# A change to a kernel

A Trainium2 kernel in Tile. Each change is traced through the code before it is run; then its result is given, and at the end why.

## The inputs

From the reference program:

~~~python
D_MODEL = 1024
BATCH = 1
SEQ = 512
DEPTH = 2
CTX_LEN = 256
GRID_W = 64
SGU_HEADS = 4
SGU_HEAD_DIM = 64
SGU_W = SGU_HEADS * SGU_HEAD_DIM
CHUNK = 128
FNET_GROUPS = 4
FNET_GROUP_DIM = 64
FNET_W = FNET_GROUPS * FNET_GROUP_DIM
MLA_HEADS = 4
QK_NOPE_DIM = 128
QK_ROPE_DIM = 64
QK_DIM = QK_NOPE_DIM + QK_ROPE_DIM
V_DIM = 128
Q_LORA = 256
KV_LORA = 128
MLA_W = MLA_HEADS * V_DIM
Q_BLOCK = 128
ROPE_THETA = 10000.0
OFF_U = 0
OFF_V = OFF_U + SGU_W
OFF_F = OFF_V + SGU_W
OFF_Q = OFF_F + FNET_W
OFF_KV = OFF_Q + Q_LORA
OFF_KR = OFF_KV + KV_LORA
IN_W = OFF_KR + QK_ROPE_DIM
MIX_W = SGU_W + FNET_W + MLA_W
N_EXPERTS = 16
EC_FACTOR = 2
D_EXPERT = 512
EPS = 1e-6
kernel_name = "hybrid_dit_sgu_fnet_mla_ecmoe"
_drawn_inputs = setup_inputs
def setup_inputs(seed: int = 0) -> dict:
    key = jax.random.key(seed)
    ks = jax.random.split(key, 22)
    def nrm(k, shape, scale):
        return jax.random.normal(k, shape, jnp.float32) * scale
    return {
        "x": nrm(ks[0], (BATCH, SEQ, D_MODEL), 1.0),
        "c": nrm(ks[1], (BATCH, D_MODEL), 1.0),
        "ctx": nrm(ks[2], (BATCH, CTX_LEN, D_MODEL), 1.0),
        "c_ctx": nrm(ks[3], (D_MODEL,), 1.0),
        "w_ada": nrm(ks[4], (DEPTH, D_MODEL, 6 * D_MODEL), 0.5 * D_MODEL ** -0.5),
        "b_ada": nrm(ks[5], (DEPTH, 6 * D_MODEL), 0.01),
        "w_in": nrm(ks[6], (DEPTH, D_MODEL, IN_W), D_MODEL ** -0.5),
        "sgu_norm": 1.0 + nrm(ks[7], (DEPTH, SGU_W), 0.01),
        "w_sgu": nrm(ks[8], (DEPTH, SGU_HEADS, CHUNK, CHUNK), CHUNK ** -0.5),
        "b_sgu": 1.0 + nrm(ks[9], (DEPTH, SGU_HEADS, CHUNK), 0.01),
        "q_lora_norm": 1.0 + nrm(ks[10], (DEPTH, Q_LORA), 0.01),
        "w_uq": nrm(ks[11], (DEPTH, Q_LORA, MLA_HEADS * QK_DIM), Q_LORA ** -0.5),
        "kv_lora_norm": 1.0 + nrm(ks[12], (DEPTH, KV_LORA), 0.01),
        "w_ukv": nrm(ks[13], (DEPTH, KV_LORA, MLA_HEADS * (QK_NOPE_DIM + V_DIM)), KV_LORA ** -0.5),
        "q_norm": 1.0 + nrm(ks[14], (DEPTH, QK_DIM), 0.01),
        "k_norm": 1.0 + nrm(ks[15], (DEPTH, QK_DIM), 0.01),
        "w_out": nrm(ks[16], (DEPTH, MIX_W, D_MODEL), MIX_W ** -0.5),
        "w_router": nrm(ks[17], (DEPTH, D_MODEL, N_EXPERTS), D_MODEL ** -0.5),
        "w_gate": nrm(ks[18], (DEPTH, N_EXPERTS, D_MODEL, D_EXPERT), D_MODEL ** -0.5),
        "w_up": nrm(ks[19], (DEPTH, N_EXPERTS, D_MODEL, D_EXPERT), D_MODEL ** -0.5),
        "w_down": nrm(ks[20], (DEPTH, N_EXPERTS, D_EXPERT, D_MODEL), D_EXPERT ** -0.5),
    }
def setup_inputs(seed=0):
    import zlib
    import numpy as np
    out = dict(_drawn_inputs(seed))
    spreads = {}
    factors = {'ctx': 4.679,
     'b_ada': 4.495,
     'sgu_norm': 8.0,
     'b_sgu': 8.0,
     'q_lora_norm': 8.0,
     'kv_lora_norm': 8.0,
     'q_norm': 8.0,
     'k_norm': 8.0}
    for name, (base, spread) in spreads.items():
        noise = np.random.default_rng([zlib.crc32(name.encode()), seed]).standard_normal(out[name].shape)
        drawn = base * np.exp(spread * noise) if base else spread * noise
        out[name] = __import__('jax').numpy.asarray(drawn.astype(out[name].dtype))
    for name, factor in factors.items():
        out[name] = (out[name] * factor).astype(out[name].dtype)
    return out
~~~

## The kernel

This version passes the check below. Parts that the changes do not touch are left out, as marked.

~~~python
import math
from contextlib import ExitStack
import numpy as np
import concourse.bass as bass
import concourse.tile as tile
from concourse import mybir
from concourse.masks import make_identity
from concourse._compat import with_exitstack
F32 = mybir.dt.float32
F32R = mybir.dt.float32r
BF16 = mybir.dt.bfloat16
I32 = mybir.dt.int32
U32 = mybir.dt.uint32
AF = mybir.ActivationFunctionType
OP = mybir.AluOpType
AX = mybir.AxisListType
# ... lines 17 to 25 left out
NT2 = 7
FG2 = (3, 7)
FH = 1
PG = lambda l, p, a: p
AW = lambda l, p, a: a
A1 = lambda l, p, a: a if l else p
RP = {"W2": PG, "W3": AW, "four": AW, "Wuq": AW, "Wo": PG}
OV1 = 4
# ... lines 34 to 40 stand in the diff
FK = 2
@with_exitstack
def tile_hybrid_dit(ctx: ExitStack, tc: tile.TileContext, I: dict, out: bass.AP, mark=lambda s: None):
    nc = tc.nc
    D = 1024
    LT, CT = 4, 2
    NE = 16
    act, dve, pool, pe = nc.scalar, nc.vector, nc.gpsimd, nc.tensor
    cst = ctx.enter_context(tc.tile_pool(name="cst", bufs=1))
    pgp = ctx.enter_context(tc.tile_pool(name="pgp", bufs=NPG))
    wk = ctx.enter_context(tc.tile_pool(name="wk", bufs=2))
    st = ctx.enter_context(tc.tile_pool(name="st", bufs=4))
    ps = ctx.enter_context(tc.tile_pool(name="ps", bufs=1, space=PSUM))
    dr = ctx.enter_context(tc.tile_pool(name="dr", bufs=1, space=DRAM))
    uid = [0]
    def nm(s):
        uid[0] += 1
        return f"{s}{uid[0]}"
    def page(dt=F32):
        return pgp.tile([128, PGW], dt, tag="pg", name=nm("pg"), bufs=NPG)
    def awp(dt=F32):
        return pgp.tile([128, PGW], dt, tag="aw", name=nm("aw"), bufs=NAW)
    def psA():
        return ps.tile([128, 1024], F32, tag="A", name=nm("A"), bufs=2)
    def psB():
        return ps.tile([128, 512], F32, tag="B", name=nm("B"), bufs=4)
    def t4(dt=F32):
        return wk.tile([128, 1024], dt, tag="t4", name=nm("t4"), bufs=NT4)
# ... lines 69 to 75 stand in the diff
        return ap.bitcast(F32)
    def copy(o, i, **k):
        act.activation(o, i, AF.Copy, **k)
    def sub(eng, lo, full, hi):
        eng.tensor_tensor(lo, full, f(hi), op=OP.subtract)
# ... lines 81 to 88 stand in the diff
        mm(o, a[1], b[0], False, last)
    def rms(o, ss, n):
        pool.tensor_scalar(o, ss, 1.0 / n, EPS, op0=OP.mult, op1=OP.add)
        e = mhalf[:, :o.shape[-1]]
        if len(o.shape) == 3:
            e = mhalf[:, :1].unsqueeze(1).to_broadcast(list(o.shape))
        pool.tensor_tensor(o, o, e, op=OP.pow)
    def sumsq(acc, src):
        j = t2(BF16) if src.shape[-1] <= 512 else wk.tile([128, 1024], BF16, tag="t2", name=nm("t2"), bufs=NT2)
        act.activation(j[:, :src.shape[-1]], src, AF.Square, accum_out=acc)
# ... lines 99 to 108 left out
    dve.tensor_tensor(sel, ident[:, 0:16], ident[:, 32:48], op=OP.add)
    dve.tensor_tensor(sel, sel, ident[:, 64:80], op=OP.add)
    dve.tensor_tensor(sel, sel, ident[:, 96:112], op=OP.add)
    ccol = cst.tile([128, 2, 8], F32, name="ccol")
    ld(ccol[:, 0, :], I["c"].rearrange("o (p j) -> p (o j)", j=8))
    ld(ccol[:, 1, :], I["c_ctx"].rearrange("(p j) -> p j", j=8))
    cT = cst.tile([128, 8, 32], F32, name="cT")
    pool.memset(cT, 0.0)
    act.activation(cT[:, :, 0:2].rearrange("p j s -> p s j"), ccol, AF.Silu)
    cols = {}
    rows = {}
    mod1 = {}
    mod2 = {}
    adps = {}
    def ada_load(l, hf, u, w):
        v = I["w_ada"][l].rearrange("(p j) n -> p j n", j=8)[:, 2 * u:2 * u + 2]
        for c in range(2):
# ... lines 126 to 139 stand in the diff
            mod1[l] = cst.tile([128, 2, 32], F32, tag="mod1", name=f"mod1_{l}", bufs=2)
            mod2[l] = cst.tile([128, 2, 16], F32, tag="mod2", name=f"mod2_{l}", bufs=2)
        m = mod1[l]
        a = t2()
        copy(a[:, 0:256], p[:, 0:256])
        t = psB()
        for x in range(2):
            pe.transpose(t[:, x * 128:(x + 1) * 128], a[:, x * 128:(x + 1) * 128], ident)
        tv = t[:, 0:256].rearrange("p (b c r w) -> p b c r w", b=2, c=2, r=2)
        def part(v, c):
            return v.rearrange("p (c h r b) -> p c h b r", c=2, h=2, r=2)[:, c, hf]
        for s in range(2):
            for c in range(2):
                dve.tensor_tensor(part(m[:, s, 0:16], c), tv[:, :, c, :, s], part(cols[l][:, 7:23], c), op=OP.add)
        dve.tensor_scalar(m[:, :, 8 + 4 * hf:12 + 4 * hf], m[:, :, 8 + 4 * hf:12 + 4 * hf], 1.0, None, op0=OP.add)
    def ada_unit(l, g, j):
        if j == 0:
            adps[l, g] = psB()
        p = adps[l, g]
        w = awp()
        ld(w[:, 0:2048], I["w_ada"][l].rearrange("(p j) n -> p j n", j=8)[:, j, g * 2048:(g + 1) * 2048])
        for q in range(4):
            mm(p[32 * q:32 * q + 32, :], cT[:, j, :], w[:, q * 512:(q + 1) * 512], j == 0, j == 7)
# ... lines 163 to 165 left out
    def ada_finish(l, g):
        p = adps[l, g]
        a = t2()
        copy(a, p)
        m = mod1[l]
        t = psB()
# ... lines 172 to 176 left out
        for s in range(2):
            dve.tensor_tensor(m[:, s, o:o + 8].rearrange("p (j q) -> p q j", j=2), tv[:, :, js[0]:js[1], s], bv,
                              op=OP.add)
        m = mod2[l]
        for kh in range(2):
            t = psB()
            for k in range(4):
                for h in range(2):
                    mm(t[64 * h:64 * h + 64, k * 128:(k + 1) * 128], a[:, 4 * kh + k::8], ident, True, True)
            tv = t.rearrange("p (k j w) -> p k j w", k=4, j=4)
            for h in range(2):
                o = (0 if g == 1 else 8) + 4 * kh
                dst = m[64 * h:64 * h + 64, :, o:o + 4]
                j = (2 if g == 1 else 0) + h
                bv = cols[l][64 * h:64 * h + 64, 55 + 8 * (g - 1) + 4 * kh:59 + 8 * (g - 1) + 4 * kh]
                dve.tensor_tensor(dst.rearrange("p s k -> p k s"), tv[64 * h:64 * h + 64, :, j, 0:2],
                                  bv.unsqueeze(2).to_broadcast([64, 4, 2]), op=OP.add)
        if g == 2:
            dve.tensor_scalar(m[:, :, 8:16], m[:, :, 8:16], 1.0, None, op0=OP.add)
    def gate_b(g, l, which, s):
        for h in range(2):
            p = psB()
            for k in range(4):
                c = 16 + 8 * (which - 1) + 4 * h + k
                pe.transpose(p[:, k * 128:(k + 1) * 128], mod1[l][:, s, c:c + 1].to_broadcast([128, 128]), ident)
            if h:
                dve.tensor_copy(g[:, 512:1024], p)
            else:
                copy(g[:, 0:512], p)
# ... lines 206 to 214 left out
    def after(a, b):
        tc.add_manual_dep(a.ins, b.ins.name, mybir.DependencyInfo(mybir.DependencyClass.Sync,
                                                                  mybir.DependencyReason.DATA), reason="order")
# ... lines 218 to 224 left out
    def fill(n):
        for _ in range(min(n, len(queue))):
            mark("+ada")
            queue.pop(0)()
            mark("-ada")
# ... lines 230 to 238 left out
    def load_rows(l, r, kn):
        def src(o, n):
            return bass.AP(tensor=I["rowp"].tensor, offset=I["rowp"].offset + l * 640 + o, ap=[[0, 128], [1, n]])
        ld(r, src(0, 512))
        ld(kn, src(512, 128))
        rows[l] = r
    def load_w(src, c0, n, scale=None, later=None, rp=page):
        K = src.shape[0] // 128
        kk = max(1, 2048 // n)
        W = []
        v = src.rearrange("(k p) n -> p k n", p=128)
        for i, k0 in enumerate(range(0, K, kk)):
            m = min(kk, K - k0)
            raw, hi, lo = rp(), page(F32R), page(F32R)
            rv = raw[:, 0:m * n].rearrange("p (k n) -> p k n", k=m)
            hm = m if later is None else m // 2
            for j in range(0, m, hm):
                ld(rv[:, j:j + hm], v[:, k0 + j:k0 + j + hm, c0:c0 + n])
            def fin(i=i, k0=k0, m=m, hi=hi, lo=lo, raw=raw, rv=rv):
                if scale is not None:
                    for j in range(m):
                        dve.tensor_scalar(rv[:, j], rv[:, j], scale[:, k0 + j:k0 + j + 1], None, op0=OP.mult)
                copy(hi[:, 0:m * n], raw[:, 0:m * n])
                sub(pool if i % 2 else dve, lo[:, 0:m * n], raw[:, 0:m * n], hi[:, 0:m * n])
            def part(j, eng, m=m, hi=hi, lo=lo, raw=raw):
                c = slice(j * n, (j + m // 2) * n)
                copy(hi[:, c], raw[:, c])
                sub(eng, lo[:, c], raw[:, c], hi[:, c])
            if later is None:
                fin()
            else:
                later.append(lambda p=part: p(0, dve))
                later.append(lambda p=part, m=m: p(m // 2, pool))
            for j in range(m):
                W.append((hi[:, j * n:(j + 1) * n], lo[:, j * n:(j + 1) * n]))
        return W
    def proj_k(o, H, L, a, W, k, K):
        mm3(o, (H[k][:, a * 128:(a + 1) * 128], L[k][:, a * 128:(a + 1) * 128]), W[k], k == 0, k == K - 1)
    def proj(o, H, L, a, W, fl=()):
        for k in range(len(W)):
            proj_k(o, H, L, a, W, k, len(W))
            if k in fl:
                fill(1)
    def steps(n, *stages):
        S = len(stages)
        def one(i):
            for z in range(S):
                if 0 <= i - z < n:
                    stages[z](i - z)
        return [lambda i=i: one(i) for i in range(n + S - 1)]
# ... lines 289 to 293 left out
        for _, i, j in todo:
            chains[i][j]()
    def rope(tab, src, a, dst, nh):
# ... lines 297 to 305 left out
        dve.tensor_tensor(dst, src, cs.unsqueeze(1).to_broadcast([128, nh, 64]), op=OP.mult)
        dve.tensor_tensor(dst, dst, b[:, 0:64 * nh].rearrange("p (h e) -> p h e", h=nh), op=OP.add)
    def layer(l):
        last = l == 1
        win = I["w_in"][l]
# ... lines 311 to 313 left out
        mark("ln1")
        def ln1_load(s):
            n = CT if s else LT
            src = (c_d if s else x_d) if l == 0 else (xc_d if s else None)
            pgs = [page()[:, 0:2048].rearrange("p (a d) -> p a d", a=2) for _ in range(n // 2)]
            for a in range(n):
                if src is not None:
                    ld(pgs[a // 2][:, a % 2], src[a * 128:(a + 1) * 128, :])
            return pgs
        def ln1(s, pgs):
            n = CT if s else LT
            ss, r = small(4), small(4)
            for a in range(n):
                xa = xi = pgs[a // 2][:, a % 2]
                if l and s == 0:
                    xi = xres[a // 2][:, a % 2]
                sumsq(ss[:, a:a + 1], xi)
                rms(r[:, a:a + 1], ss[:, a:a + 1], D)
                dve.tensor_scalar(xa, xi, r[:, a:a + 1], None, op0=OP.mult)
        w1f = []
        if l == 0:
            load_cols(0)
            xl = ln1_load(0)
            wa = [ada_load(0, 0, u, page()) for u in range(4)]
            W1 = load_w(win, 768, 448, later=w1f)
            wb = [ada_load(0, 1, u, page()) for u in range(4)]
            xcx = ln1_load(1)
            ln1(0, xl)
            mark("+ada")
            for u in range(4):
                ada_half(0, 0, u, wa[u])
            mark("-ada")
            load_cols(1)
        else:
            W1 = load_w(win, 768, 448)
            xl, xcx = ln1_load(0), ln1_load(1)
            ln1(0, xl)
            ln1(1, xcx)
        mark("ht")
        HS = {}
        raws = {}
        pgl, pgc = page(), page()
        rope_t = pgc[:, 1024:1536].rearrange("p (c a d) -> p c a d", c=2, a=4)
        krs = pgc[:, 1536:1920].rearrange("p (i e) -> p i e", i=6)
        def ht_step(s, pgs, hi, lo, i):
            n = CT if s else LT
            w = n * 128
            g = 4 // n
            m = mod1[l]
            t = psB()
            for z in range(g):
                k = i * g + z
                for a in range(n):
                    pe.transpose(t[:, z * w + a * 128:z * w + (a + 1) * 128],
                                 pgs[a // 2][:, a % 2, k * 128:(k + 1) * 128], ident)
            for z in range(g):
                k = i * g + z
                kk = 2048 // w
                o = (k % kk) * w
                h_, l_ = hi[k // kk][:, o:o + w], lo[k // kk][:, o:o + w]
                src = t[:, z * w:(z + 1) * w]
                act.activation(h_, src, AF.Identity, scale=m[:, s, 8 + k:9 + k], bias=m[:, s, k:k + 1])
                u = t2()
                dve.tensor_scalar(u[:, :w], src, m[:, s, 8 + k:9 + k], m[:, s, k:k + 1], op0=OP.mult, op1=OP.add)
                sub(pool if k % 2 else dve, l_, u[:, :w], h_)
# ... lines 379 to 470 stand in the diff
            i = 2 * j
            act.activation(upv[:, i:i + 2], tv[:, :, 0:256], AF.Gelu_apprx_tanh)
            act.activation(vv, tv[:, :, 256:512], AF.Gelu_apprx_tanh)
            for z in range(2):
                sumsq(sv[:, i + z:i + z + 1], vv[:, z])
            rms(rv[:, i:i + 2], sv[:, i:i + 2], 256)
            for z in range(2):
# ... lines 478 to 483 stand in the diff
        flv = flo[:, 0:1536].rearrange("p (i e) -> p i e", i=6)
        for j in range(npair):
            s, a0 = (0, 2 * j) if j < 2 else (1, 0)
            t = psB()
            for z in range(2):
                proj(t[:, z * 256:(z + 1) * 256], HS[s][0], HS[s][1], a0 + z, W3)
                fill(FG3)
            i = 2 * j
            split(t.rearrange("p (z e) -> p z e", z=2), fhv[:, i:i + 2], flv[:, i:i + 2])
        mark("cT")
        rq, rkv = small(8), small(8)
        cTp = {}
        kvpg = page(F32R)
        for s in (0, 1):
            n = CT if s else LT
            w = n * 128
            q_too = not (last and s)
# ... lines 501 to 503 left out
            for a in range(n):
                i = a + 4 * s
                d = raws[s, a]
                if q_too:
                    dve.tensor_scalar(d[:, 0:256], d[:, 0:256], rq[:, i:i + 1], None, op0=OP.mult)
                dve.tensor_scalar(d[:, 256:384], d[:, 256:384], rkv[:, i:i + 1], None, op0=OP.mult)
            def tpose(ft, hi, lo):
                t = psB()
                for a in range(n):
                    pe.transpose(t[:, a * 128:(a + 1) * 128], raws[s, a][:, ft * 128:(ft + 1) * 128], ident)
                split(t[:, 0:w], hi, lo)
                cTp[s, ft] = (hi, lo)
            if q_too:
                qpg = page(F32R)
# ... lines 518 to 521 left out
        after(dve.tensor_tensor(rows[l][:, 256:384], rows[l][:, 256:384], pgc[:, 1920:2048], op=OP.mult), g1_end)
        raw = krs[:, 0:6]
        pool.tensor_tensor(raw, raw, rows[l][:, 448:512].unsqueeze(1).to_broadcast([128, 6, 64]), op=OP.mult)
        kb = t2()[:, 0:256].rearrange("p (a c z i) -> p a c z i", a=4, c=2, z=2)
        kv5 = krs[:, 0:4].rearrange("p a (c z i) -> p a c z i", c=2, z=2)
        sn5 = rope_t[:, 1].rearrange("p a (c z i) -> p a c z i", c=2, z=2)
        for z in range(2):
            for c in range(2):
                pool.tensor_tensor(kb[:, :, c, z], kv5[:, :, c, 1 - z], sn5[:, :, c, z], op=OP.mult)
        dve.tensor_tensor(krs[:, 0:4], krs[:, 0:4], rope_t[:, 0], op=OP.mult)
        dve.tensor_tensor(kv5, kv5, kb, op=OP.add)
# ... lines 533 to 536 left out
        def ypages(s, k0, k1):
            n = CT if s else LT
            w = n * 128
            per = 1024 // w
            for k in range(k0, k1):
                if (k - k0) % per == 0:
                    p = page(F32R)
                o = ((k - k0) % per) * 2 * w
                yT[s, k] = (p[:, o:o + w], p[:, o + w:o + 2 * w])
        mark("sgu")
        ni = 4 if last else 6
        wsr = t2()
# ... lines 549 to 614 left out
        for s in streams:
            def mk(s=s):
# ... lines 617 to 671 left out
        def q_post(i):
# ... lines 673 to 680 left out
            dst = qr[:, 0:256] if s == 0 else q[:, 512:768]
# ... lines 682 to 783 left out
        def att_p(n):
            s, h, a = units[n]
            t = aS[n]
            W = 256 if s else 768
# ... lines 788 to 865 left out
        WT = {}
# ... lines 867 to 874 left out
        def wout_stages(s):
            n = CT if s else LT
            w = n * 128
            src = c_d if s else x_d
            C = WT[s] = dict(ss=small(8), r=small(4))
            g = g1p[:, s * 1024:(s + 1) * 1024]
            ys = ([yT[s, k][0] for k in range(8)], [yT[s, k][1] for k in range(8)])
            C["aff"] = t2()
            if l == 0 and s == 0:
                for z in range(2):
                    xres[z] = page()[:, 0:2048].rearrange("p (a d) -> p a d", a=2)
                for a in range(LT):
                    ld(xres[a // 2][:, a % 2], src[a * 128:(a + 1) * 128, :])
            if s:
                xc = page()[:, 0:2048].rearrange("p (a d) -> p a d", a=2)
                for a in range(n):
                    ld(xc[:, a], src[a * 128:(a + 1) * 128, :])
            for a in range(n):
                C["x", a] = xc[:, a] if s else xres[a // 2][:, a % 2]
            def w_mm(a, h):
                t = C["t", a, h] = psA()[:, 0:512]
                proj(t, ys[0], ys[1], a, Wo[h])
            def w_add(a, h):
                xt, t = C["x", a], C["t", a, h]
                hs = slice(h * 512, (h + 1) * 512)
                u = t2()
                dve.tensor_tensor(u, t, g[:, hs], op=OP.mult)
                dve.tensor_tensor(xt[:, hs], xt[:, hs], u, op=OP.add)
                act.activation(t2()[:, 0:512], xt[:, hs], AF.Square, scale=1.0 / 32,
                               accum_out=C["ss"][:, 2 * a + h:2 * a + h + 1])
            def w_post(a):
# ... lines 906 to 911 left out
                pool.tensor_scalar(r, ss[:, 0:1], ss[:, 1:2], EPS, op0=OP.add, op1=OP.add)
                pool.tensor_tensor(r, r, mhalf[:, 0:1], op=OP.pow)
                dve.tensor_scalar(u, xt, r, None, op0=OP.mult)
                pool.dma_start(xr_d[s][a * 128:(a + 1) * 128, :], u)
            def w_t(a):
                t = [psB(), psB()]
# ... lines 918 to 921 left out
            def w_r(a):
                hT = C["h", a]
                t = psB()
                for k in range(8):
                    mm(t[32 * (k % 4):32 * (k % 4) + 32, 384:512], wr[:, k, :], hT[:, k * 128:(k + 1) * 128],
                       k < 4, k >= 4)
                lgs = t2()[:, 0:128]
                copy(lgs, t[:, 384:512])
                lg = t[:, 0:16]
                mm(lg, lgs, sel, True, True)
                mx, sm, af = small(1), small(1), small(16)
                dve.reduce_max(mx, lg, axis=AX.X)
                dve.tensor_scalar(mx, mx, -1.0, None, op0=OP.mult)
                act.activation(af, lg, AF.Exp, bias=mx, accum_out=sm)
                dve.reciprocal(sm, sm)
                dve.tensor_scalar(af, af, sm, None, op0=OP.mult)
                pe.transpose(t[0:16, 128:256], af, ident)
# ... lines 939 to 964 stand in the diff
            gc = cst.tile([128, 16], F32, tag=f"gc{s}", name=nm("gc"), bufs=1)
            for o in (0, 16):
                dve.tensor_copy(gc[0:64, o // 2:o // 2 + 8], t[0:64, o:o + 16:2])
                dve.tensor_copy(gc[64:128, o // 2:o // 2 + 8], t[64:128, o + 1:o + 16:2])
            ig = cst.tile([64, 16], I32, tag=f"ig{s}", name=nm("ig"), bufs=1)
            dve.tensor_copy(ig, t[0:64, 16:32])
            sc = ig
            if s:
                sc = cst.tile([64, 16], I32, tag="isc", name=nm("isc"), bufs=1)
                dve.tensor_scalar(sc, t[0:64, 16:32], 2.0, hcol, op0=OP.mult, op1=OP.add)
            R[s] = (gc, ig, sc)
        Wt = {}
        M = {}
        def wpages(names, p, kt):
            kk = kt // 2
            n = 2048 // kk
            for z in range(2):
                for name, i in ((name, i) for name in names for i in range(2)):
                    g = awp() if (kt == 4 and z == 1) else page()
                    wload(g[:, 0:2048], I[name][l, 2 * p + i].rearrange("(p k) n -> p (k n)", k=kt)
# ... lines 985 to 987 left out
        def loads_gu(p):
            if p < 8:
                mark("moe")
                wpages(("w_gate", "w_up"), p, 8)
        def loads_d(p):
            if p < 8:
                mark("moe")
                wpages(("w_down",), p, 4)
        xc2 = xc_d.rearrange("n (h d) -> (n h) d", h=2)
        def prep(s, p):
            ig = R[s][1]
            xg = t4()
            if s == 0:
                for i in range(2):
                    e = 2 * p + i
                    pool.indirect_dma_start(out=xg[64 * i:64 * i + 64], out_offset=None, in_=xr_d[0],
                                            in_offset=bass.IndirectOffsetOnAxis(ap=ig[:, e:e + 1], axis=0))
            else:
                for i in range(4):
                    e = 2 * p + i
                    pool.indirect_dma_start(out=xg[32 * i:32 * i + 32], out_offset=None, in_=xr_d[1],
                                            in_offset=bass.IndirectOffsetOnAxis(ap=ig[0:32, e:e + 1], axis=0))
            M["xg", s, p] = xg
        def prep_t(s, p):
            xg = M["xg", s, p]
            t = [psB(), psB()]
# ... lines 1014 to 1020 left out
        def gu(s, p):
            xs = M["xs", s, p]
            if s == 0:
                t = psA()
                for z, name in enumerate(("w_gate", "w_up")):
                    for k in range(8):
                        for i in range(2):
                            mm(t[64 * i:64 * i + 64, z * 512:(z + 1) * 512],
                               xs[:, k * 128 + 64 * i:k * 128 + 64 * i + 64], Wt[name, p, i, k], k == 0, k == 7)
                hd = t2()
                act.activation(hd, t[:, 0:512], AF.Silu)
                dve.tensor_tensor(hd, hd, t[:, 512:1024], op=OP.mult)
            else:
                t = psB()
                for k in range(8):
                    for q in range(4):
                        i = q % 2
                        b = k * 128 + 64 * (p % 2) + 32 * i
                        mm(t[32 * q:32 * q + 32], xs[:, b:b + 32], Wt["w_up" if q >= 2 else "w_gate", p, i, k],
                           k == 0, k == 7)
                hd = t2()
                act.activation(hd[64:128], t[0:64], AF.Silu)
                dve.tensor_tensor(hd[64:128], hd[64:128], t[64:128], op=OP.mult)
            M["hd", s, p] = hd
        def th_(s, p):
            hd = M["hd", s, p]
            t = psB()
            r = slice(64, 128) if s else slice(0, 128)
            w = 64 if s else 128
            for k in range(4):
                pe.transpose(t[:, k * w:(k + 1) * w], hd[r, k::4], ident[r, r])
            hT = t2()
            copy(hT[:, 0:4 * w], t[:, 0:4 * w])
            M["hT", s, p] = hT
        def dn(s, p):
            hT = M["hT", s, p]
            gc, ig, sc = R[s]
            t = psB() if s else psA()
            if s == 0:
                for k in range(4):
                    for h in range(2):
                        for i in range(2):
                            mm(t[64 * i:64 * i + 64, h * 512:(h + 1) * 512],
                               hT[:, k * 128 + 64 * i:k * 128 + 64 * i + 64],
                               Wt["w_down", p, i, k][:, h * 512:(h + 1) * 512], k == 0, k == 3)
                yh, yl = t4(F32R), t4(F32R)
                for h in range(2):
                    hs = slice(h * 512, (h + 1) * 512)
                    dve.scalar_tensor_tensor(t[:, hs], t[:, hs], gc[:, p:p + 1], gb[:, hs], op0=OP.mult, op1=OP.mult)
                copy(yh, t)
                sub(dve, yl, t, yh)
                oh = t2(F32R)
                dve.tensor_scalar(oh, iota, gc[:, 8 + p:9 + p], None, op0=OP.is_equal)
                M["y", p] = (yh, yl, oh)
                return
            for k in range(4):
                for q in range(4):
                    i, h = q // 2, q % 2
                    mm(t[32 * q:32 * q + 32, 0:512], hT[:, k * 64 + 32 * i:k * 64 + 32 * i + 32],
                       Wt["w_down", p, i, k][:, h * 512:(h + 1) * 512], k == 0, k == 3)
            y = t2()
            dve.scalar_tensor_tensor(y, t[:, 0:512], gc[:, p:p + 1], gh, op0=OP.mult, op1=OP.mult)
            for i in range(2):
                e = 2 * p + i
                pool.indirect_dma_start(out=xc2, out_offset=bass.IndirectOffsetOnAxis(ap=sc[:, e:e + 1], axis=0),
                                        in_=y[64 * i:64 * i + 64], in_offset=None, compute_op=OP.add)
        def scat(p):
            yh, yl, oh = M["y", p]
            for a in range(LT):
                xa = xres[a // 2][:, a % 2]
                for h in range(2):
                    hs = slice(h * 512, (h + 1) * 512)
                    t = psB()
                    o1 = oh[:, a * 128:(a + 1) * 128]
                    mm(t, o1, yh[:, hs], True, False)
                    mm(t, o1, yl[:, hs], False, True)
                    dve.tensor_tensor(xa[:, hs], xa[:, hs], t, op=OP.add)
                if last and p == 7:
                    ld(out_d[a * 128:(a + 1) * 128, :], xa)
        if not last:
            mark("wout1")
            n1, m1, d1, p1, q1, r1 = wout_stages(1)
            mark("wout0")
            n0, m0, d0, p0, q0, r0 = wout_stages(0)
            T = [(m1, d1, a) for a in range(n1)] + [(m0, d0, a) for a in range(n0)]
            skew(len(T), lambda i: T[i][0](T[i][2], 0), lambda i: T[i][1](T[i][2], 0))
            mark("wout1")
            skew(n1, lambda a: m1(a, 1), p1, q1)
            mark("wout0")
            m0(0, 1)
            for a in range(n1):
                r1(a)
            router_a(1)
            router_b(1)
            prep(1, 0)
            loads_gu(0)
            loads_gu(1)
            mark("wout0")
            skew(n0, lambda a: m0(a, 1) if a else None, p0, q0, r0)
# ... lines 1120 to 1125 stand in the diff
            mark("wout0")
            router_b(0)
        else:
            mark("wout0")
            n0, m0, d0, p0, q0, r0 = wout_stages(0)
            skew(n0, lambda a: m0(a, 0), lambda a: d0(a, 0))
            skew(n0, lambda a: m0(a, 1), p0, q0, r0)
            loads_gu(0)
# ... lines 1134 to 1139 stand in the diff
            loads_d(0)
            prep(0, 0)
            prep(0, 1)
            prep_t(0, 0)
            gu(0, 0)
            for p in range(8):
                loads_gu(p + 2)
                loads_d(p + 1)
                if p + 1 < 8:
                    prep_t(0, p + 1)
                if p + 2 < 8:
                    prep(0, p + 2)
                if p + 1 < 8:
                    gu(0, p + 1)
                th_(0, p)
                dn(0, p)
                if p:
                    scat(p - 1)
            scat(7)
        else:
            loads_d(0)
            prep(0, 0)
            prep(0, 1)
            prep_t(0, 0)
            gu(0, 0)
            for p in range(8):
                loads_gu(p + 2)
                loads_d(p + 1)
                if p + 1 < 8:
                    prep_t(0, p + 1)
                if p + 2 < 8:
                    prep(0, p + 2)
                if p % 2 == 0 and p + 2 < 8:
                    prep(1, p + 2)
                if p + 1 < 8:
                    gu(0, p + 1)
                th_(0, p)
                dn(0, p)
                if p % 2 == 1 and p + 1 < 8:
                    prep_t(1, p + 1)
                if p and p + 1 < 8:
                    gu(1, p + 1)
                th_(1, p)
                dn(1, p)
                if p:
                    scat(p - 1)
            scat(7)
    for l in range(2):
        if l:
            for hf in range(2):
                for u in range(4):
                    queue.append(lambda hf=hf, u=u: ada_half(1, hf, u, ada_load(1, hf, u, awp())))
        for g in (1, 2):
            for j in range(8):
# ... lines 1194 to 1196 left out
    mark(f"free {tile.free_sbuf_bytes_per_partition(tc)}")
def _consts():
# ... lines 1199 to 1202 left out
    rope = np.zeros((2, 512, 64), f32)
    for c, pos in enumerate((n // 64, n % 64)):
        ang = (pos.astype(f32)[:, None] * freqs.astype(f32)).astype(f32).astype(np.float64)
        rope[0, :, c * 32:c * 32 + 16] = np.cos(ang)
        rope[0, :, c * 32 + 16:c * 32 + 32] = np.cos(ang)
        rope[1, :, c * 32:c * 32 + 16] = -np.sin(ang)
        rope[1, :, c * 32 + 16:c * 32 + 32] = np.sin(ang)
# ... lines 1210 to 1220 left out
    return {"rope": rope, "dftn": dftn, "dftd": dftd}
def _arrays(inputs):
# ... lines 1223 to 1227 left out
    for l in range(2):
        cp.append(np.concatenate([a["b_sgu"][l].T, a["q_lora_norm"][l].reshape(2, 128).T,
                                  a["kv_lora_norm"][l].reshape(1, 128).T, a["b_ada"][l].reshape(48, 128).T,
                                  a["b_ada"][l, 3072:4096].reshape(128, 8),
                                  a["b_ada"][l, 4096:5120].reshape(128, 8)], axis=1))
    o["colp"] = np.ascontiguousarray(np.stack(cp))
    o["rowp"] = np.ascontiguousarray(np.concatenate([a["sgu_norm"], a["q_norm"], a["k_norm"][:, 128:],
                                                         a["k_norm"][:, :128]], axis=1))
    o.update(_consts())
    return {k: np.ascontiguousarray(v) for k, v in o.items()}
_OUTS = [((1, 512, 1024), "float32")]
def kernel(**inputs):
# ... lines 1240 to 1244 left out
    for name, a in _arrays(inputs).items():
        arrays[f"in_{name}_dram"] = a
        args[name] = nc.dram_tensor(f"in_{name}_dram", a.shape, mybir.dt.from_np(a.dtype), kind="ExternalInput").ap()
    shape, dtype = _OUTS[0]
    o = nc.dram_tensor("out_0_dram", shape, mybir.dt.from_np(np.dtype(dtype)), kind="ExternalOutput").ap()
# ... lines 1250 to 1253 left out
~~~

## The check

Each version is built for the chip and then run in the instruction-level simulator with its race detector on. The run must end, and the outputs must be finite and agree with the reference within bounds. A version can fail by a data race, a semaphore race, a deadlock, NaN or inf, wrong values, a read of memory that it has not written, or a refusal by the build. The simulator fills memory that was never written with NaN and refuses most reads of bytes that still belong to an earlier tile. Tile gives a tile its slot at its first write; tiles of one tag take their slots in the order in which the code first writes them, while other ready work may be reordered; a deadlock over slots is found when the kernel is built.

## Change 1, to the kernel above

~~~diff
--- before.py
+++ after.py
@@ -34,7 +34,7 @@
 OV2 = 0
 XW = 4
 KVS = lambda m, p, r, s, t: (m, p, r, s, t)
-FS = 1
+FS = 2
 FG3 = 1
 FX = 0
 FQ = 1
@@ -69,7 +69,7 @@
     def t2(dt=F32):
         return wk.tile([128, 512], dt, tag="t2", name=nm("t2"), bufs=NT2)
     def small(w, dt=F32):
-        return st.tile([128, w], dt, tag=f"s{w}", name=nm("s"), bufs=2 if w > 32 else 6)
+        return st.tile([128, w], dt, tag=f"s{w}", name=nm("s"), bufs=4 if w == 16 else 6)
     def ld(o, i):
         return nc.sync.dma_start(o, i)
     def f(ap):
@@ -81,8 +81,10 @@
     def split(src, hi, lo, eng=None):
         copy(hi, src)
         sub(eng or dve, lo, src, hi)
+    lastmm = [None]
     def mm(o, a, b, first, last):
-        pe.matmul(o, a, b, start=first, stop=last, skip_group_check=True)
+        lastmm[0] = pe.matmul(o, a, b, start=first, stop=last, skip_group_check=True)
+        return lastmm[0]
     def mm3(o, a, b, first, last):
         mm(o, a[0], b[0], first, False)
         mm(o, a[0], b[1], False, False)
@@ -126,14 +128,16 @@
             ld(w[:, 0:2048].rearrange("p (j c n) -> p j c n", j=2, c=2)[:, :, c],
                v[:, :, c * 1024 + hf * 512:c * 1024 + (hf + 1) * 512])
         return w
-    def ada_half(l, hf, u, w):
+    def ada_half(l, hf, u, w, dep=None):
         if u == 0:
             adps[l, 0, hf] = psB()
         p = adps[l, 0, hf]
         for j in range(2):
             for q in range(4):
-                mm(p[32 * q:32 * q + 32, 0:256], cT[:, 2 * u + j, :],
-                   w[:, j * 1024 + q * 256:j * 1024 + (q + 1) * 256], u + j == 0, u + j == 4)
+                x = mm(p[32 * q:32 * q + 32, 0:256], cT[:, 2 * u + j, :],
+                       w[:, j * 1024 + q * 256:j * 1024 + (q + 1) * 256], u + j == 0, u + j == 4)
+                if dep and j + q == 0:
+                    after(x, dep)
         if u < 3:
             return
         if hf == 0:
@@ -379,92 +383,110 @@
                 HS[s][0].append(h_)
                 HS[s][1].append(l_)
         ssq, sskv, sskr = small(8), small(8), small(8)
-        for s in (0, 1):
+        hl, acc, w2f = {}, {}, []
+        def ht(s, i):
+            mark("ht")
+            if s not in HS:
+                n = CT if s else LT
+                HS[s] = ([], [])
+                hl[s] = [page(F32R) for _ in range(n // 2)], [page(F32R) for _ in range(n // 2)]
+            ht_step(s, xcx if s else xl, *hl[s], i)
+        def g1(s, i):
+            mark("ht")
             n = CT if s else LT
-            pgs = xcx if s else xl
-            HS[s] = ([], [])
-            hi = [page(F32R) for _ in range(n // 2)]
-            lo = [page(F32R) for _ in range(n // 2)]
             nq = 0 if (last and s) else 256
-            acc = [psA() for _ in range(n // 2)]
-            g = 4 // n
-            wd = nq + 192
-            def g1(i):
-                for z in range(g):
-                    k = i * g + z
-                    Wk = [None] * k + [tuple(x[:, 256 - nq:448] for x in W1[k])]
-                    for a in range(n):
-                        proj_k(acc[a // 2][:, (a % 2) * 512:(a % 2) * 512 + wd], HS[s][0], HS[s][1], a, Wk, k, 8)
-            if s:
-                W2 = load_w(win, 0, 512, rp=RP["W2"](l, page, awp))
-            else:
-                load_rows(l, pgl[:, 1536:2048], pgc[:, 1920:2048])
-                ld(rope_t, I["rope"].rearrange("c (a p) d -> p c a d", p=128))
-            if l == 0 and s == 0:
-                def hts(k):
-                    mark("ht")
-                    ht_step(s, pgs, hi, lo, k)
-                def adb(u):
-                    mark("+ada")
-                    ada_half(0, 1, u, wb[u])
-                    mark("-ada")
-                hts(0)
-                w1f[0]()
-                hts(1)
-                w1f[1]()
-                hts(2)
-                w1f[2]()
-                adb(0)
-                hts(3)
-                w1f[3]()
-                adb(1)
-                g1(0)
-                adb(2)
-                g1(1)
-                adb(3)
-                for k in range(2, 8):
-                    if k < 6:
-                        hts(k + 2)
-                    mark("ht")
-                    g1(k)
-                    if k == 2:
-                        ln1(1, xcx)
-                    if k >= 4:
-                        fill(FS)
-            else:
-                for x in steps(8 // g, lambda i: ht_step(s, pgs, hi, lo, i), g1):
-                    x()
-                    fill(FH)
+            if s not in acc:
+                if s:
+                    acc[s] = [psB()[:, 0:nq + 192] for _ in range(2)]
+                else:
+                    p2 = [psA() for _ in range(2)]
+                    acc[s] = [p2[a // 2][:, (a % 2) * 512:(a % 2) * 512 + nq + 192] for a in range(4)]
+            for k in range(i * (4 // n), (i + 1) * (4 // n)):
+                Wk = [None] * k + [tuple(x[:, 256 - nq:448] for x in W1[k])]
+                for a in range(n):
+                    proj_k(acc[s][a], HS[s][0], HS[s][1], a, Wk, k, 8)
+        def g1_post(s):
+            n = CT if s else LT
+            nq = 0 if (last and s) else 256
             for a in range(n):
-                i = a + 4 * s
                 dst = (pgc if s else pgl)[:, a * 384:(a + 1) * 384]
-                src = acc[a // 2][:, (a % 2) * 512:(a % 2) * 512 + wd]
-                dve.tensor_copy(dst[:, 256 - nq:384], src[:, 0:wd - 64])
-                copy(krs[:, i], src[:, wd - 64:wd])
+                src = acc[s][a]
+                dve.tensor_copy(dst[:, 256 - nq:384], src[:, 0:nq + 128])
+                copy(krs[:, a + 4 * s], src[:, nq + 128:nq + 192])
                 raws[s, a] = dst
+        def squares(o, src, junk):
+            n = src.shape[1]
+            jv = junk[:, 0:n * src.shape[2]].rearrange("p (a e) -> p a e", a=n)
+            act.activation(jv, src, AF.Square)
+            return dve.reduce_sum(o, jv, axis=AX.X)
+        def g1_sq(s):
+            n = CT if s else LT
             rv3 = (pgc if s else pgl)[:, 0:384 * n].rearrange("p (a e) -> p a e", a=n)
             sl = slice(4 * s, 4 * s + n)
-            def squares(o, src, junk):
-                jv = junk[:, 0:n * src.shape[2]].rearrange("p (a e) -> p a e", a=n)
-                act.activation(jv, src, AF.Square)
-                return dve.reduce_sum(o, jv, axis=AX.X)
             squares(sskv[:, sl], rv3[:, :, 256:384], t2())
-            if nq:
+            if not (last and s):
                 squares(ssq[:, sl], rv3[:, :, 0:256], t4())
-            g1_end = squares(sskr[:, sl], krs[:, sl], t2())
-        mark("G2")
-        W3 = load_w(win, 512, 256, rp=RP["W3"](l, page, awp))
+            return squares(sskr[:, sl], krs[:, sl], t2())
+        def consts():
+            load_rows(l, pgl[:, 1536:2048], pgc[:, 1920:2048])
+            ld(rope_t, I["rope"].rearrange("c (a p) d -> p c a d", p=128))
+        if l == 0:
+            def adb(u):
+                mark("+ada")
+                ada_half(0, 1, u, wb[u], lastmm[0])
+                mark("-ada")
+            ht(0, 0)
+            w1f[0]()
+            ht(0, 1)
+            w1f[1]()
+            ht(0, 2)
+            w1f[2]()
+            g1(0, 0)
+            adb(0)
+            ht(0, 3)
+            w1f[3]()
+            g1(0, 1)
+            adb(1)
+            g1(0, 2)
+            adb(2)
+            adb(3)
+            ht(0, 4)
+            ht(0, 5)
+            g1(0, 3)
+            W2 = load_w(win, 0, 512, later=w2f, rp=RP["W2"](l, page, awp))
+            consts()
+            fill(FS)
+            ln1(1, xcx)
+            for k in range(4, 8):
+                if k < 6:
+                    ht(0, k + 2)
+                g1(0, k)
+                fill(FS)
+        else:
+            ht(0, 0)
+            consts()
+            for k in range(8):
+                if k < 7:
+                    ht(0, k + 1)
+                if k == 3:
+                    W2 = load_w(win, 0, 512, later=w2f, rp=RP["W2"](l, page, awp))
+                g1(0, k)
         rv, sv = small(8), small(8)
         up, vhi, vlo = page(), page(F32R), page(F32R)
         upv = up[:, 0:1536].rearrange("p (i e) -> p i e", i=6)
         vhv = vhi[:, 0:1536].rearrange("p (i e) -> p i e", i=6)
         vlv = vlo[:, 0:1536].rearrange("p (i e) -> p i e", i=6)
         npair = 2 if last else 3
-        for j in range(npair):
+        g2t = {}
+        def g2(j, z):
+            mark("G2")
             s, a0 = (0, 2 * j) if j < 2 else (1, 0)
-            t = psA()
-            for z in range(2):
-                proj(t[:, z * 512:(z + 1) * 512], HS[s][0], HS[s][1], a0 + z, W2, FG2)
+            if z == 0:
+                g2t[j] = psA()
+            t = g2t[j]
+            proj(t[:, z * 512:(z + 1) * 512], HS[s][0], HS[s][1], a0 + z, W2, FG2)
+            if z == 0:
+                return
             tv = t.rearrange("p (z e) -> p z e", z=2)
             v = t2()
             vv = v.rearrange("p (z e) -> p z e", z=2)
@@ -478,6 +500,29 @@
                 dve.scalar_tensor_tensor(vv[:, z], vv[:, z], rv[:, i + z:i + z + 1], rows[l][:, 0:256],
                                          op0=OP.mult, op1=OP.mult)
             split(vv, vhv[:, i:i + 2], vlv[:, i:i + 2])
+        for x in w2f:
+            x()
+        g1_post(0)
+        ht(1, 0)
+        ht(1, 1)
+        g2(0, 0)
+        g1(1, 0)
+        ht(1, 2)
+        g2(0, 1)
+        g1(1, 1)
+        ht(1, 3)
+        g2(1, 0)
+        g1(1, 2)
+        g1(1, 3)
+        g1_post(1)
+        g1_sq(0)
+        g1_end = g1_sq(1)
+        mark("G2")
+        W3 = load_w(win, 512, 256, rp=RP["W3"](l, page, awp))
+        g2(1, 1)
+        for j in range(2, npair):
+            g2(j, 0)
+            g2(j, 1)
         mark("G3")
         fhi, flo = page(F32R), page(F32R)
         fhv = fhi[:, 0:1536].rearrange("p (i e) -> p i e", i=6)
@@ -939,26 +984,45 @@
                 dve.tensor_copy(C["aff"][0:16, a * 128:(a + 1) * 128], t[0:16, 128:256])
             return n, w_mm, w_add, w_post, w_t, w_r
         R = {}
-        def router_a(s):
-            n = CT if s else LT
-            w = n * 128
-            aa = [WT[s]["aff"][0:16, 0:w], t2()[0:16, 0:w]]
-            cap = 2 * w // NE
-            tk = t2()[0:16]
-            vals, xf, ix = tk[:, 0:128], tk[:, 128:256], tk[:, 256:320].bitcast(U32)
+        def top(s, c0, w, cap):
+            aff = WT[s]["aff"]
+            b2 = t2()[0:16]
+            aa = [aff[0:16, c0:c0 + w], b2[:, 0:w]]
+            vals, xf = (st.tile([128, 64], F32, tag="rt", name=nm("rt"), bufs=4)[0:16, 0:cap] for _ in range(2))
+            ix = b2[:, 256:256 + cap].bitcast(U32)
             for q in range(cap // 8):
                 v8 = vals[:, 8 * q:8 * q + 8]
                 dve.max(v8, aa[q % 2])
                 if q < cap // 8 - 1:
                     dve.match_replace(aa[(q + 1) % 2], v8, aa[q % 2], -1.0)
                 dve.max_index(ix[:, 8 * q:8 * q + 8], v8, aa[q % 2])
-            R[s] = dict(vals=vals, xf=xf, ix=ix, cap=cap)
+            if c0:
+                dve.tensor_scalar(xf, ix, float(c0), None, op0=OP.add)
+            else:
+                dve.tensor_copy(xf, ix)
+            return vals, xf
+        def router_a(s):
+            R[s] = top(s, 0, 256, 32 if s else 64)
+        def router_m(s):
+            va, xa = R[s]
+            vb, xb = top(s, 256, 256, 64)
+            rv, rx = vb[:, ::-1], xb[:, ::-1]
+            m = t2()[0:16]
+            mk, dx = m[:, 0:64], m[:, 64:128]
+            dve.tensor_tensor(mk, va, rv, op=OP.is_ge)
+            dve.tensor_tensor(dx, xa, rx, op=OP.subtract)
+            dve.tensor_tensor(va, va, rv, op=OP.max)
+            dve.tensor_tensor(dx, dx, mk, op=OP.mult)
+            dve.tensor_tensor(xa, dx, rx, op=OP.add)
         def router_b(s):
-            vals, xf, ix, cap = (R[s][x] for x in ("vals", "xf", "ix", "cap"))
-            for q in range(1, 128 // cap):
-                dve.tensor_copy(vals[:, q * cap:(q + 1) * cap], vals[:, 0:cap])
-            for q in range(128 // cap):
-                dve.tensor_copy(xf[:, q * cap:(q + 1) * cap], ix[:, 0:cap])
+            va, xa = R[s]
+            cap = 32 if s else 64
+            tk = t2()[0:16]
+            vals, xf = tk[:, 0:128], tk[:, 128:256]
+            dve.tensor_copy(vals.rearrange("p (q c) -> p q c", c=cap),
+                            va.unsqueeze(1).to_broadcast([16, 128 // cap, cap]))
+            dve.tensor_copy(xf.rearrange("p (q c) -> p q c", c=cap),
+                            xa.unsqueeze(1).to_broadcast([16, 128 // cap, cap]))
             t = psB()
             pe.transpose(t[:, 0:16], vals, ident[0:16, 0:16])
             pe.transpose(t[:, 16:32], xf, ident[0:16, 0:16])
@@ -1120,6 +1184,7 @@
             prep_t(1, 0)
             mark("wout0")
             router_a(0)
+            router_m(0)
             mark("moe")
             gu(1, 0)
             gu(1, 1)
@@ -1134,6 +1199,7 @@
             loads_gu(1)
             mark("wout0")
             router_a(0)
+            router_m(0)
             router_b(0)
         mark("moe")
         if last:
~~~

### Trace

1. Hunks in order.
- `FS` goes from 1 to 2.
- `small`: tag s16 goes from 6 slots to 4; widths above 32 go from 2 to 6.
- `mm` records and returns its matmul.
- `ada_half` takes `dep`.
- The G1 loop is split into `ht`, `g1`, `g1_post`, `g1_sq`, `consts`. Context accumulators move from tag A to tag B. W2 is loaded with `later=w2f`.
- G2 becomes `g2(j, z)`, interleaved with context G1. W3 loads after that.
- The router splits 512 tokens into two halves, `top` twice plus `router_m`. New tag `rt` has 4 slots of 256 bytes. `router_m(0)` is called twice in the text, once per layer branch.

2. Manual dependency. `after(x, dep)` puts x behind `lastmm[0]`, the same direction as the kept `after(dve.tensor_tensor(rows...), g1_end)`. For adb(0), dep is the last matmul of `g1(0, 0)`; adb(1) follows g1(0,1); adb(2) follows g1(0,2); adb(3) follows adb(2). Could it close a cycle? g1(0,2) needs ht(0,2), whose columns k=2 and 8+2 of `mod1` come from half 0. ht(0,4), the first user of half 1, stands after adb(3). All edges point backwards. `after` is defined before `layer` runs, so the closure resolves.

3. Layer 0 order against W1. `load_w(win, 768, 448, later=w1f)`: kk=4, two chunks, two parts each, four closures, each covering two k. g1(0,0) and g1(0,1) need w1f[0]; g1(0,2) and g1(0,3) need w1f[1]; g1(0,4) needs w1f[2]; all are called earlier. The loop: k=4 does ht(0,6), g1(0,4); k=5 does ht(0,7), g1(0,5); k=7 only g1. Eight `HS[0]` entries exist in time. `ln1(1, xcx)` precedes ht(1,0).

4. Context. n=2, so `ht_step` makes k=2i and 2i+1, and `g1(1, i)` consumes `range(2i, 2i+2)`. ht(1,0..3) each stand before g1(1,0..3). One hi and one lo page hold 8*256 = 2048 columns. In layer 1, nq=0 and W1 columns 256:448 give width 192; `g1_post` copies 128 into dst 256:384 and 64 into `krs`. Shapes agree.

5. PSUM. Tag A has 2 slots. `g1_post(0)` reads both accumulators before g2(0,0) takes one; g2(1,0) takes the other; g2(0,1) reads out its own. Tag B has 4: two context accumulators, an open `adps`, and one ht tile make 4. Does a queue item need a fifth? At j=7 `ada_finish` does `copy(a, p)`, the last read of p, before its `t` is written, so the count stays 4; the same holds in `ada_half`. An ht tile's readers need only t2 and hi/lo slots. Tight, but no circular wait. Each accumulator has its own bank, so no start flag clears another group's bits, as the Trainium skill's PSUM page describes for shared banks.

6. Tag pg. NPG is in a left-out line, so compare peaks. Old, at the context hi/lo: W1 4, xcx 1, pgl and pgc 2, stream hi/lo 4, W2 4, context 2, total 17 (19 with `xres` in layer 1). New, at w2f: 4+1+2+4+raw 2+W2 4 = 17; then the raws go and context pages enter: 17. At g2(0,1), up, vhi and vlo would make 20. Is that a deadlock if NPG is smaller? Nothing in ht(1,2..3) or g1(1,1..3) reads those three. The next page written is W3's. So these three can wait for W1 (4) and xcx (1) to be released. Then 15 with them and 17 with W3, as before the change.

7. While up waits, tile v of `g2(0,1)` holds one t2 slot of 7 and the PSUM tile holds one A slot. ht(1,3) takes two transient t2; g2(1,0) uses the other A slot; g2(1,1) stays in the same tile. That closes step 6.

8. Order of small tiles. `rv`, `sv` are now first written before `ssq`, `sskv`, `sskr`. Five of 6 s8 slots; rq and rkv come after g2 has ended, when rv and sv are free. For s16, `af` in `w_r` dies at its transpose; 4 slots suffice there. Other users of wide smalls, if any, are not printed.

9. w2f: chunks of m=4, n=512, parts 0:1024 and 1024:2048, so every hi/lo column is written before g2(0,0). `rows` and `rope_t` are loaded by `consts()` in both branches before use. `g1_end` is the last `reduce_sum`, so the kept ordering has its name. Junk for ssq is 4*256 = 1024 columns of t4, exact.

10. Fills. Old layer 0: 4 plus 5; new: 2 plus 4*2 = 10. Old layer 1: 9 plus 5; new: none in G1. Would a unit of layer 1 be missing before `gate_b` or `mod2[1]`? Layer 0 gets one more than before, so `mod1[1]` is not later. Layer 1's later drains are in left-out lines; this stays open.

11. Router top. s=0: cap 64, two halves of 256. `b2[:, 0:256]` is the scratch and ix is at 256:320, no overlap. For c0=256 the ping-pong writes only `aff` columns 256:512, so the first half is not needed intact. q=0 reads aff and replaces into b2; q=7 reads b2 and makes no replacement. `max_index` searches the same buffer as `max`. xf adds 256.0 to uint32 indices, exact in fp32. s=1: w=256, cap 32, same as before.

12. Merge. Both lists descend; max(va[i], vb[63-i]) over i yields the 64 largest of 128. Any global top-64 element is in its half's top 64. Check: with k winners from a, positions 0..k-1 face vb[63..64-k], all losers; position k faces vb[63-k], a winner. Mask is computed before `va` is overwritten. `(xa-rx)*mk+rx` picks the matching index, integers exact. The order is no longer sorted, but each slot carries its own gate and index. `vb[:, ::-1]` is a step of -1 along the free dimension, which the Vector engine page admits as a step; whether the slice is accepted by the builder is not printed.

13. `rt` slots: layer 0's context pair is last read in `router_b(1)`, before `router_a(0)` is written. Stream needs va, xa, vb, xb: 4 of 4. `router_b` fills all of 0:128 in both tk parts: 2*64 or 4*32. Nothing unwritten reaches the transposes. All two-input DVE operands start at partition 0.

14. Weighing. No certain fault was met. Remaining doubts are the fills missing in layer 1 and the negative slice. The riskiest new access is the context accumulators in tag B beside an open `adps`; `copy(a, p)` as p's last read keeps that count at four. The forecast is that it passes.

Verdict before the run: it passes the check (chance of passing: 77 in 100).

### Result

The version deadlocked.

~~~text
DeadlockException: Deadlock detected!
Tile pg660_3604 (needed by I-3605, InstDMACopy from kernel.py::74) is waiting for a slot of tag 'pg' of pool 'pgp' (bufs=18); all of that tag's slots are held by pg576_3102, pg591_3166, pg592_3167, pg645_3574, pg646_3576, pg647_3578, pg648_3580, pg649_3582, pg650_3584, pg651_3586, pg652_3588, pg653_3590, pg654_3592, pg655_3594, pg656_3596, pg657_3598, pg658_3600, pg659_3602.
If the tiles on a line above must be live at the same time, raise bufs= for their tag or give some of them another tag.
  line 1316, in kernel: with _tile.TileContext(nc) as tc:
~~~

## Trying a fix

The message names one tag: `pg660`, sixteenth page of layer 0's `loads_gu(0)` and `loads_gu(1)`, finds 18 slots taken by fifteen siblings (`pg645` to `pg659`), both `xres` pages (`pg591`, `pg592`) and `pg576`, likely a gate page that `dn` reads. Nineteen pages fit only once `gu(0, 0)` frees pages of pair 0. That needs `prep(0, 0)`, hence `router_b(0)`. The change put `tk = t2()` inside `router_b`, after `gu(1, 1)`. One tag's tiles are first written in code order, so `tk` waits for that call's `hd`, whose Silu waits for matmuls reading `pg660`: a cycle. Before, `tk` was written in `router_a`. A repair must write it before `gu(1, 0)`. Moving only the copies keeps the expert matmuls ahead of the router transposes in the order of the code. The other router calls have no `gu` between.

~~~diff
--- before.py
+++ after.py
@@ -1002,6 +1002,18 @@
                 dve.tensor_copy(xf, ix)
             return vals, xf
+        def router_r(s):
+            va, xa = R[s]
+            cap = 32 if s else 64
+            tk = t2()[0:16]
+            vals, xf = tk[:, 0:128], tk[:, 128:256]
+            dve.tensor_copy(vals.rearrange("p (q c) -> p q c", c=cap),
+                            va.unsqueeze(1).to_broadcast([16, 128 // cap, cap]))
+            dve.tensor_copy(xf.rearrange("p (q c) -> p q c", c=cap),
+                            xa.unsqueeze(1).to_broadcast([16, 128 // cap, cap]))
+            R[s] = (vals, xf)
         def router_a(s):
             R[s] = top(s, 0, 256, 32 if s else 64)
+            if s:
+                router_r(s)
         def router_m(s):
             va, xa = R[s]
@@ -1015,13 +1027,7 @@
             dve.tensor_tensor(dx, dx, mk, op=OP.mult)
             dve.tensor_tensor(xa, dx, rx, op=OP.add)
+            router_r(s)
         def router_b(s):
-            va, xa = R[s]
-            cap = 32 if s else 64
-            tk = t2()[0:16]
-            vals, xf = tk[:, 0:128], tk[:, 128:256]
-            dve.tensor_copy(vals.rearrange("p (q c) -> p q c", c=cap),
-                            va.unsqueeze(1).to_broadcast([16, 128 // cap, cap]))
-            dve.tensor_copy(xf.rearrange("p (q c) -> p q c", c=cap),
-                            xa.unsqueeze(1).to_broadcast([16, 128 // cap, cap]))
+            vals, xf = R[s]
             t = psB()
             pe.transpose(t[:, 0:16], vals, ident[0:16, 0:16])
~~~

`tk` now gets its t2 slot and both copies before `gu(1, 0)`, so `router_b(0)` needs only a tag B tile and `gu(0, 0)` can free pages for `pg660`. One t2 tile lives across two `gu` calls, as before the change, and the `rt` tiles end sooner. Values are unchanged. The main risk is layer 1, which this stop may have hidden: with `xres` live its page count reaches 18 and relies on early context transposes; its missing fills are the other doubt. Chance of passing: 72 in 100.

The patched version passed the check.

The run confirms that the patch clears the deadlock and that no second fault followed, though the patched version was not run on a chip. It cures the fault by restoring the early first write of `tk`, adds no ordering beyond that, and gives up no part of the change. The forecast's "needs only a tag B tile" is false: `router_b` also takes `gc` and `ig`, of tags of their own. Its "A repair must write it before `gu(1, 0)`" is too strict. `hd` of `gu(1, 0)` waits only for pages of pair 0, all of which hold slots in the message, so a first write of `tk` between the two `gu` calls would also come before the `hd` that closes the cycle, and a tag of its own for `tk` would take it out of that order. What `pg576` holds is inferred, since the lines that make the gate pages are left out. The layer 1 doubts did not come true.

## Why change 1 failed

The deciding rule is the check's stated one: tiles of one tag are first written in the order in which the code writes them. Before the change `router_b` took only a `psB` tile and `cst` tiles with tags of their own, so nothing in it queued behind the `hd` of `gu(1, 1)`. The PSUM tile of `gu(1, 1)` is first written at k=0, from a page already loaded, so it blocked nothing.

On a chip. The build stops while the instructions are being ordered, so no program exists and nothing reaches a chip.

The trace in hindsight. Step 13 stopped short: its statements hold, but it checked `rt` slots and that "`router_b` fills all of 0:128 in both tk parts", and never asked where the new `tk = t2()` falls in the order of tag t2. Step 11 likewise checked only values and overlap. No step visited the sequence `router_m(0)`, `gu(1, 0)`, `gu(1, 1)`, `router_b(0)`, in which only the call `router_m(0)` is new, although the diff prints its neighbourhood.

The printed `wpages` gives 8 `page()` tiles per `loads_gu` and so 16 for two, besides the two `xres` pages. Writing out the t2 order around `gu(1, 1)` would then have shown the risk. Certainty also needs the slot count and the third long-lived page.

Step 6 confined its page count to G1 and G2. Its figure of 19 pages in layer 1 of the old kernel cannot be a set that must be live at once: the message gives `bufs=18`, the diff does not change NPG, and the old kernel passed. Step 14 therefore ranked doubts from the wrong part: neither the fills nor the negative slice is what the build reported, and both stand unchanged in the patched version, which passed.

To carry over. When a change moves a tile's allocation from one helper to a later one, place its first write in the tag's order and check that no tile now ahead of it in that order waits for anything that needs the moved work, such as a load whose slot is freed only after that work.
